# A change to a kernel

A Trainium2 kernel in raw Bass. Each change is traced through the code before it is run; then its result is given, and at the end why.

## The inputs

From the reference program:

~~~python
D_MODEL = 1024
BATCH = 1
SEQ = 512
DEPTH = 2
CHUNK = 64
N_MIXERS = 2
N_A_LAYERS = (DEPTH + 1) // 2
N_B_LAYERS = DEPTH // 2
RMS_EPS = 1e-6
A_HEADS = 16
A_HEAD_DIM = D_MODEL // A_HEADS
A_KV_RANK = D_MODEL // 4
A_IDX_HEADS = 8
A_IDX_DIM = 64
A_TOPK_MAX = 256
A_QBLOCK = 128
A_SPLITS = [A_HEADS * A_HEAD_DIM,
            A_HEADS * A_HEAD_DIM + A_KV_RANK,
            A_HEADS * A_HEAD_DIM + A_KV_RANK + A_IDX_HEADS * A_IDX_DIM,
            A_HEADS * A_HEAD_DIM + A_KV_RANK + A_IDX_HEADS * A_IDX_DIM + A_IDX_DIM]
A_IN_COLS = A_SPLITS[-1] + A_IDX_HEADS
B_K_HEADS = 8
B_V_HEADS = 16
B_HEAD_DIM = 128
B_CONV = 4
B_KEY_WIDTH = B_K_HEADS * B_HEAD_DIM
B_VAL_WIDTH = B_V_HEADS * B_HEAD_DIM
B_CONV_WIDTH = 2 * B_KEY_WIDTH + B_VAL_WIDTH
B_IN_COLS = B_CONV_WIDTH + B_VAL_WIDTH + 2 * B_V_HEADS
P_HEADS = 8
P_N_KEYS = 128
P_N_EXPERTS = P_N_KEYS * P_N_KEYS
P_QUERY_DIM = 256
P_HALF = P_QUERY_DIM // 2
P_TOPK = 16
P_TOKEN_BLOCK = 128
def setup_inputs(seed: int = 0) -> dict:
    key = jax.random.key(seed)
    ks = jax.random.split(key, 20)
    nrm = jax.random.normal
    D = D_MODEL
    dt = jnp.exp(jax.random.uniform(ks[10], (N_B_LAYERS, B_V_HEADS),
                                    minval=float(np.log(1e-3)), maxval=float(np.log(0.1))))
    return {
        "x": nrm(ks[0], (BATCH, SEQ, D), jnp.float32),
        "c": nrm(ks[1], (BATCH, D), jnp.float32),
        "a_w_in": nrm(ks[2], (N_A_LAYERS, D, A_IN_COLS)) * D ** -0.5,
        "a_kv_norm": 1.0 + 0.02 * nrm(ks[3], (N_A_LAYERS, A_KV_RANK)),
        "a_w_uk": nrm(ks[4], (N_A_LAYERS, A_KV_RANK, A_HEADS, A_HEAD_DIM)) * A_KV_RANK ** -0.5,
        "a_w_uv": nrm(ks[5], (N_A_LAYERS, A_KV_RANK, A_HEADS, A_HEAD_DIM)) * A_KV_RANK ** -0.5,
        "a_w_out": nrm(ks[6], (N_A_LAYERS, A_HEADS * A_HEAD_DIM, D)) * (A_HEADS * A_HEAD_DIM) ** -0.5,
        "b_w_in": nrm(ks[7], (N_B_LAYERS, D, B_IN_COLS)) * D ** -0.5,
        "b_conv": nrm(ks[8], (N_B_LAYERS, B_CONV, 1, B_CONV_WIDTH)) * B_CONV ** -0.5,
        "b_a_log": jnp.log(jax.random.uniform(ks[9], (N_B_LAYERS, B_V_HEADS), minval=1.0, maxval=16.0)),
        "b_dt_bias": dt + jnp.log(-jnp.expm1(-dt)),
        "b_out_norm": 1.0 + 0.02 * nrm(ks[11], (N_B_LAYERS, B_HEAD_DIM)),
        "b_w_out": nrm(ks[12], (N_B_LAYERS, B_VAL_WIDTH, D)) * B_VAL_WIDTH ** -0.5,
        "p_w_q": nrm(ks[13], (DEPTH, D, P_HEADS * P_QUERY_DIM)) * D ** -0.5,
        "p_sub_keys": nrm(ks[14], (DEPTH, P_HEADS, 2, P_N_KEYS, P_HALF)) * P_HALF ** -0.5,
        "p_u": nrm(ks[15], (DEPTH, P_N_EXPERTS, D)) * D ** -0.5,
        "p_v": nrm(ks[16], (DEPTH, P_N_EXPERTS, D)),
        "ada_w": nrm(ks[17], (DEPTH, D, 6 * D)) * (0.5 * D ** -0.5),
        "ada_b": 0.02 * nrm(ks[18], (DEPTH, 6 * D)),
        "final_norm": 1.0 + 0.02 * nrm(ks[19], (D,)),
    }
def setup_inputs(seed=0):
    import zlib
    import numpy as np
    out = dict(_drawn_inputs(seed))
    spreads = {}
    factors = {'a_kv_norm': 3.215, 'b_out_norm': 4.607, 'final_norm': 2.833}
    for name, (base, spread) in spreads.items():
        noise = np.random.default_rng([zlib.crc32(name.encode()), seed]).standard_normal(out[name].shape)
        drawn = base * np.exp(spread * noise) if base else spread * noise
        out[name] = __import__('jax').numpy.asarray(drawn.astype(out[name].dtype))
    for name, factor in factors.items():
        out[name] = (out[name] * factor).astype(out[name].dtype)
    return out
~~~

## The kernel

This version passes the check below. Parts that the changes do not touch are left out, as marked.

~~~python
import math
from contextlib import ExitStack, contextmanager
import concourse.bass as bass
from concourse import mybir
from concourse.alu_op_type import AluOpType as ALU
F32 = mybir.dt.float32
F32R = mybir.dt.float32r
BF16 = mybir.dt.bfloat16
U32 = mybir.dt.uint32
I32 = mybir.dt.int32
ACT = mybir.ActivationFunctionType
AX = mybir.AxisListType
ds = bass.ds
P = 128
T = 512
TT = T // P
D = 1024
KD = D // P
EPS = 1e-6
CHUNK = 64
HEADS, HD, RANK = 16, 64, 256
IH, ID = 8, 64
NARROW = 32
SEL = min(256, T // 4)
PAIR_STEPS = HEADS // 2 * TT
HALF = T // 2
HALVES = 6 * D // HALF
C_Q, C_KV, C_QI, C_KI = 0, HEADS * HD, HEADS * HD + RANK, HEADS * HD + RANK + IH * ID
C_WI = C_KI + ID
# ... lines 30 to 36 left out
PH, NK, TOPK = 8, 128, 16
# ... lines 38 to 55 left out
SH_M, SC_M, G_M, SH_F, SC_F, G_F = (KD * n for n in range(6))
# ... lines 57 to 65 left out
class Tally:
    def __init__(self, eng):
        self.eng, self.n, self.loops = eng, {}, []
    def now(self, key):
        v = self.n.get(key, 0)
        for i, per in self.loops:
            if key in per:
                v = i * per[key] + v
        return v
    def turn(self, key, by=1):
        v = self.now(key)
        self.n[key] = self.n.get(key, 0) + by
        return v
    @contextmanager
    def loop(self, times, per):
        start = dict(self.n)
        with self.eng.Fori(0, times) as i:
            self.loops.append((i, per))
            yield i
            had = {k: v - start.get(k, 0) for k, v in self.n.items() if v != start.get(k, 0)}
            assert had == per, (had, per)
            self.loops.pop()
        for k, v in per.items():
            self.n[k] = start.get(k, 0) + times * v
def hybrid_trunk(nc, x_t, c_t, ada_w, ada_b, a_w_in, a_kv_norm, a_w_uk, a_w_uv, a_w_out, b_w_in, b_conv,
# ... lines 91 to 93 left out
    def sem(name):
        if name not in sems:
            sems[name] = ctx.enter_context(nc.semaphore(name))
        return sems[name]
    def sb(name, shape, dt=F32, where=None):
        return (where or ctx).enter_context(nc.sbuf_tensor(name, shape, dt))
    def dram(name, shape, dt=F32):
        return nc.dram_tensor(name, shape, dt).ap()
    with ctx:
        bank = [ctx.enter_context(nc.psum_tensor(f"bank{b}", [P, T], F32)) for b in range(8)]
        psum_full = [sem(f"psum_full{b}") for b in range(8)]
        psum_free = [sem(f"psum_free{b}") for b in range(8)]
        xT = sb("xT", [P, KD, T])
        hT = sb("hT", [P, KD, T])
        rstd = sb("rstd", [P, T])
        mods = sb("mods", [P, 2, 6 * KD])
# ... lines 110 to 114 left out
        w_ring = sb("w_ring", [P, 2, KD, P])
# ... lines 116 to 134 stand in the diff
        qidxT = sb("qidxT", [P, 4, T], where=stage_)
        relu = sb("relu", [P, 2, T], where=stage_)
        w_ukv = sb("w_ukv", [P, 2, 2, HEADS * HD], where=stage_)
        stage_.close()
        probT = sb("probT", [P, 2, 2, TT, T], where=part)
# ... lines 140 to 145 stand in the diff
        mx = sb("mx", [P, 8], where=part)
# ... lines 147 to 153 stand in the diff
        hx = sb("hx", [P, 2, KD, T], F32R, where=part)
# ... lines 155 to 162 left out
        stage_ = ExitStack()
# ... lines 164 to 187 left out
        stage_ = ExitStack()
# ... lines 189 to 191 left out
        stage_ = ExitStack()
# ... lines 193 to 200 left out
        def raw(s):
# ... lines 202 to 206 left out
        part = ExitStack()
# ... lines 208 to 213 left out
        OT = sb("OT", [P, VH, T], where=part)
# ... lines 215 to 251 left out
        S = sb("S", [P, 2, 4, P], where=solve_)
# ... lines 253 to 272 left out
        marks = {}
        @block.tensor
        def _(pe):
            t = Tally(pe)
            def mark(stage):
                marks[stage] = {k: v for k, v in t.n.items() if isinstance(k, int) or k.startswith("split")}
            def take(b):
                pe.wait_ge(psum_free[b], t.turn(b))
            def slot_ready(s):
                pe.wait_ge(sem(f"w_loaded{s}"), t.turn(f"w{s}") * 16 + 16)
            def tile_product(s, rhs, out=None, m=P, by_block=False, between=None):
                slot_ready(s)
                take(s)
                for k in range(KD):
                    if by_block:
                        pe.wait_ge(sem("h_ready"), t.turn("h_ready") + 1)
                    mm = nc.tensor.matmul(bank[s][0:m, :], w_ring[:, s, k, 0:m], rhs[:, k, :],
                                          start=(k == 0), stop=(k == KD - 1))
                    if k == KD - 1:
                        mm.then_inc(psum_full[s], 1)
                    if between and k % 2 == 1:
                        between(k // 2)
            def narrow_rows(b, w):
                take(b)
                for k in range(KD):
                    r = NARROW * (k % 4)
                    mm = nc.tensor.matmul(bank[b][r:r + NARROW, :], w[:, k, :], hT[:, k, :],
                                          start=(k < 4), stop=(k >= KD - 4))
                mm.then_inc(psum_full[b], 1)
# ... lines 302 to 336 left out
            def modulations():
                mark("mod")
                pe.wait_ge(sem("cond_ready"), 1)
                take(3)
                for n in range(4):
                    ada_rows(n)
                    if n > 0:
                        ada_columns(n - 1)
                ada_columns(3).then_inc(psum_full[3], 1)
# ... lines 346 to 352 left out
            def norm(stage):
                for k in range(KD):
                    add_square(k)
                mark(stage)
# ... lines 357 to 376 stand in the diff
                    for h in (2 * j, 2 * j + 1):
                        b = 5 + (tt * IH + h) % 3
                        take(b)
                    for h in (2 * j, 2 * j + 1):
                        b = 5 + (tt * IH + h) % 3
                        r = ID * (h % 2)
                        nc.tensor.matmul(bank[b][:, 0:(tt + 1) * P], qidxT[r:r + ID, j, tt * P:(tt + 1) * P],
                                         kidxT[r:r + ID, 0:(tt + 1) * P], start=True, stop=True
# ... lines 385 to 391 stand in the diff
                pe.wait_ge(sem("ukv_loaded"), 32)
# ... lines 393 to 411 left out
                base = dict(marks["heads"])
                pe.wait_ge(sem("qkv_ready"), 1)
                def logits(m):
                    hp, tt = m // TT, m % TT
# ... lines 416 to 446 left out
                def outputs(hp):
                    b = 6
                    for a in range(2):
                        pe.wait_ge(psum_free[4 + a], base[4 + a] + TT * (hp + 1))
                    take(b)
                    for st in range(TT):
                        for a in range(2):
                            r = HD * a
# ... lines 455 to 463 stand in the diff
                        outputs((m - 2) // TT - 1)
                    if 0 < m < HALVES:
                        half_columns(m - 1)
                    if m < HALVES:
# ... lines 468 to 482 stand in the diff
                    if k % 4 == 3:
                        mm.then_inc(psum_full[6 + k // 4], 1)
                def split_product(s, c=P, by_block=False):
                    pe.wait_ge(sem(f"split_done{s}"), t.turn(f"split{s}") + 2)
                    take(s)
                    for k in range(KD):
                        if by_block:
                            turn_input(k)
                        hi, lo = hl[:, s, 0, k, :], hl[:, s, 1, k, :]
# ... lines 492 to 542 left out
                def down(s, first=False, last=False):
                    pe.wait_ge(sem(f"split_done{s}"), t.turn(f"split{s}") + 2)
                    pe.wait_ge(sem("w_ready"), t.turn("w_tile") + 2)
                    for j in range(KD):
                        if first:
                            take(j)
                        hi, lo = hl[:, s, 0, j, :], hl[:, s, 1, j, :]
# ... lines 550 to 564 left out
            def deltanet():
# ... lines 566 to 604 left out
                def turn(b, i, tile):
                    take(b)
                    for tt in range(TT):
                        mm = nc.tensor.transpose(bank[b][:, tt * P:(tt + 1) * P], cy[:, i % 2, tile, tt * P:(tt + 1) * P],
                                                 ident[:, :])
                    mm.then_inc(psum_full[b], 1)
# ... lines 611 to 713 left out
                def out_half(m, s):
# ... lines 715 to 717 left out
                    for k in range(KD):
# ... lines 719 to 724 left out
                        hi, lo = gw[s][:, 0, k, :], gw[s][:, 1, k, :]
# ... lines 726 to 748 left out
        def _(sp):
# ... lines 750 to 752 left out
            def load(s, src, cols=P):
                n = t.turn(f"w{s}")
                sp.wait_ge(psum_full[s], n + w_base[s])
                sp.dma_start(w_ring[:, s, :, 0:cols], src).then_inc(sem(f"w_loaded{s}"), 16)
            w_base = [0, 0]
            def tile_of(w, m0, cols=P):
                return w[:, m0:m0 + cols].rearrange("(k p) c -> p k c", p=P)
# ... lines 760 to 767 left out
            def load_half(n):
                if n >= 2:
                    sp.wait_ge(psum_full[7], marks["heads"][7] + n - 1)
# ... lines 771 to 774 left out
            sp.dma_start(xT[:, :, :], x_t.rearrange("(k p) t -> p k t", p=P)).then_inc(sem("x_loaded"), 16)
# ... lines 776 to 779 left out
            sp.dma_start(kvn[:, :], a_kv_norm).then_inc(sem("small_loaded"), 16)
# ... lines 781 to 821 stand in the diff
                    return raw(s)
                def load_query(s, i):
                    sp.dma_start(slot(s), p_w_q[l, :, ds(i * P, P)].rearrange("(k p) c -> p k c", p=P)
                                 ).then_inc(sem(f"raw_loaded{s}"), 16)
                def load_keys(s, i):
                    n, h = t.turn(f"keys{s % 2}"), s % 2
                    sp.wait_ge(psum_full[4 + h], n + marks[f"router{l}"].get(4 + h, 0) - l * PM // 2)
                    sp.dma_start(keys[:, h, :], p_keys_t[l, ds(i, 1)].rearrange("m c k -> c (m k)")
                                 ).then_inc(sem(f"keys_loaded{h}"), 16)
                def load_up(s, tile):
                    sp.dma_start(slot(s), p_u_t[l, ds(tile, 1)].rearrange("a p k c -> (a p) k c")
                                 ).then_inc(sem(f"raw_loaded{s}"), 16)
                def load_down(s, tile):
                    sp.dma_start(slot(s), p_v[l][:, ds(tile, 1), :].rearrange("p a (k c) -> p (a k) c", c=P)
                                 ).then_inc(sem(f"raw_loaded{s}"), 16)
                def store_activations(s, tile):
                    sp.wait_ge(sem(f"gelu_done{s}"), t.turn(f"gelu{s}") + 1)
                    sp.dma_start(act_dram[ds(tile, 1)].rearrange("a p t -> (a p) t"), ga(s)
# ... lines 840 to 850 stand in the diff
                with t.loop(PM // 4 - 1, {"raw0": 1, "raw1": 1, "raw2": 1, "raw3": 1, "keys0": 2, "keys1": 2}) as i:
# ... lines 852 to 920 left out
                four_tiles(NK - 8)
# ... lines 922 to 928 stand in the diff
                             ).then_inc(sem("gdn_params"), 16)
# ... lines 930 to 977 left out
                base = marks["gdn_groups"]
# ... lines 979 to 1028 left out
                def load_out(m, s):
                    sp.wait_ge(sem(f"split_done{s}"), t.turn(f"raw{s}") + 1)
                    sp.dma_start(w_ring[:, s, :, :], b_w_out[s * D:(s + 1) * D, m * P:(m + 1) * P].rearrange(
                        "(k p) c -> p k c", p=P)).then_inc(sem(f"raw_loaded{s}"), 16)
# ... lines 1033 to 1059 left out
                sp.wait_ge(sem("h_ready"), KD * 4 + k + 2)
# ... lines 1061 to 1064 left out
        def _(pool):
# ... lines 1066 to 1069 left out
            nc.gpsimd.affine_select(out=ident[:, :], in_=ident[:, :], compare_op=ALU.not_equal, fill=1.0, base=0,
                                    pattern=[[-1, P]], channel_multiplier=1).then_inc(sem("consts"), 1)
# ... lines 1072 to 1081 stand in the diff
                pool.wait_ge(sem("pool_step"), t.turn("pool_step") + 1)
            def peer(l):
# ... lines 1084 to 1087 left out
                def low(s):
                    pool.wait_ge(sem(f"high_done{s}"), t.turn(f"split{s}") + 1)
                    nc.gpsimd.tensor_tensor(hl[:, s, 1, :, :], raw(s), hl[:, s, 0, :, :].bitcast(F32), ALU.subtract
                                            ).then_inc(sem(f"split_done{s}"), 1)
# ... lines 1092 to 1118 left out
            def deltanet():
# ... lines 1120 to 1132 left out
                base = marks["gdn_heads"]
# ... lines 1134 to 1175 left out
                def output_low(g):
                    pool.wait_ge(sem("o_high"), g + 1)
                    nc.gpsimd.tensor_tensor(ohl[:, g, 1, :, :], OT[:, 4 * g:4 * g + 4, :], ohl[:, g, 0, :, :].bitcast(F32),
                                            ALU.subtract).then_inc(sem("o_low"), 1)
# ... lines 1180 to 1196 left out
        def _(act):
            t = Tally(act)
            def sync(stage):
                t.n.update(marks[stage])
            def full(b):
                act.wait_ge(psum_full[b], t.turn(b) + 1)
            def step(ins):
                ins.then_inc(sem("act_step"), 1)
# ... lines 1205 to 1216 stand in the diff
                        act.wait_ge(*x_block(k))
                    nc.scalar.activation(hT[:, k, :], xT[:, k, :], ACT.Square).then_inc(sem("squares"), 1)
                act.wait_ge(sem("var_ready"), t.turn("var") + 1)
                nc.scalar.activation(rstd[:, :], rstd[:, :], ACT.Sqrt).then_inc(sem("std_ready"), 1)
                if stage == "norm0":
                    modulations()
# ... lines 1223 to 1229 stand in the diff
                        ins = nc.scalar.activation(hT[:, k, :], hT[:, k, :], ACT.Identity,
# ... lines 1231 to 1243 stand in the diff
            def evac(b, dst, src=None, func=ACT.Copy):
                full(b)
                nc.scalar.activation(dst, bank[b][:, :] if src is None else src, func).then_inc(psum_free[b], 1)
# ... lines 1247 to 1253 stand in the diff
                full(0)
# ... lines 1255 to 1260 stand in the diff
                evac(1, relu[:, 0, :])
                full(1)
                nc.scalar.activation(widx[:, :, :], bank[1][:, 0:TT * IH].rearrange("p (t h) -> p t h", h=IH), ACT.Copy,
                                     scale=(IH ** -0.5) * (ID ** -0.5)).then_inc(sem("idx_ready"), 1)
                act.wait_ge(sem("idx_ready"), 2)
                act.sem_inc(psum_free[1], 1)
                for m in range(4):
                    b = m % 2
                    full(b)
# ... lines 1270 to 1275 stand in the diff
                        b = 5 + n % 3
                        full(b)
                        if n >= 2:
# ... lines 1279 to 1284 stand in the diff
                for m in range(KD):
                    evac(6 + m % 2, vA[:, m // 2, (m % 2) * T:(m % 2 + 1) * T])
                sync("heads")
                act.wait_ge(psum_free[0], t.now(0))
                act.wait_ge(psum_free[1], t.now(1))
                act.wait_ge(psum_free[5], t.now(5))
                act.wait_ge(psum_free[6], t.now(6))
                act.wait_ge(psum_free[7], t.now(7))
# ... lines 1293 to 1301 left out
                def turned(m):
                    hp, tt = m // TT, m % TT
                    for a in range(2):
                        b = 4 + a
                        full(b)
# ... lines 1307 to 1312 stand in the diff
                    if 2 <= m < PAIR_STEPS + 2:
# ... lines 1314 to 1322 stand in the diff
                def high(s, used=None):
                    n = t.turn(f"raw{s}")
                    act.wait_ge(sem(f"raw_loaded{s}"), n * 16 + 16)
# ... lines 1326 to 1329 left out
                    nc.scalar.activation(hl[:, s, 0, :, :], raw(s), ACT.Copy).then_inc(sem(f"high_done{s}"), 1)
# ... lines 1331 to 1425 left out
            def deltanet():
# ... lines 1427 to 1539 left out
                base = marks["gdn_groups"]
# ... lines 1541 to 1571 left out
                    weight_high(m, 1)
# ... lines 1573 to 1588 stand in the diff
            act.wait_ge(sem("small_loaded"), 48)
            norm("norm4", gain=fnorm, x_block=lambda k: (psum_free[k], marks["norm4"][k]))
        @block.vector
        def _(dve):
            t = Tally(dve)
            def sync(stage):
                t.n.update(marks[stage])
            def full(b):
                dve.wait_ge(psum_full[b], t.turn(b) + 1)
# ... lines 1598 to 1602 left out
            def modulations(first, last, scales):
                full(3)
                dve.wait_ge(sem("small_loaded"), 48)
                flat = mods[:, :, :].rearrange("p l c -> p (l c)")
                nc.vector.tensor_tensor(flat[:, first:last], bank[3][:, first:last],
                                        adab[:, :, :].rearrange("p l c -> p (l c)")[:, first:last], ALU.add
                                        ).then_inc(psum_free[3], 1)
                dve.wait_ge(psum_free[3], t.now(3))
# ... lines 1611 to 1617 stand in the diff
                                        ).then_inc(sem("var_ready"), 1)
                dve.wait_ge(sem("var_ready"), t.turn("var") + 1)
                dve.sem_inc(psum_free[2], 1)
# ... lines 1621 to 1634 stand in the diff
                sync("attn")
                full(2)
                nc.vector.tensor_scalar(rstd[:, :], bank[2][:, :], 1.0 / RANK, EPS, ALU.mult, ALU.add
# ... lines 1638 to 1679 left out
                def maxima(m):
                    tt, s = m % TT, 2 * (m % 4)
                    N = (tt + 1) * P
                    for a in range(2):
# ... lines 1684 to 1686 left out
                        nc.vector.tensor_tensor_reduce(lg[:, b, 0:N], bank[b][:, 0:N], maskb[:, tt, 0:N], 1.0, TAKEN,
                                                       ALU.add, ALU.max, mx[:, s + a:s + a + 1]).then_inc(psum_free[b], 1)
                    for a in range(2):
                        dve.wait_ge(psum_free[2 * (m % 2) + a], t.now(2 * (m % 2) + a))
                    nc.vector.tensor_scalar(nmx[:, s:s + 2], mx[:, s:s + 2], -(HD ** -0.5), None, ALU.mult
                                            ).then_inc(sem("nmx_ready"), 1)
                def normalise(m):
# ... lines 1694 to 1697 left out
                    dve.wait_ge(sem("rinv_ready"), m + 1)
# ... lines 1699 to 1709 stand in the diff
                dve.wait_ge(sem("mods_ready"), 3)
                for c in (SC_M, SC_F):
# ... lines 1712 to 1723 stand in the diff
                        dve.wait_ge(psum_free[b], t.now(b))
# ... lines 1725 to 1910 left out
            def deltanet():
# ... lines 1912 to 2051 left out
                def gated_outputs(n):
                    g, tt = n // TT, n % TT
                    full(4)
                    to = OT[:, 4 * g:4 * g + 4, tt * P:(tt + 1) * P]
# ... lines 2056 to 2061 left out
                for n in range(STEPS):
# ... lines 2063 to 2072 left out
                    if tt < TT - 1:
# ... lines 2074 to 2076 left out
                        for a in range(4):
                            to, added = S[:, (n + 1) % 2, a, :], bank[1][:, a * P:(a + 1) * P]
# ... lines 2079 to 2107 left out
                for m in range(KD):
# ... lines 2109 to 2111 left out
                    nc.vector.scalar_tensor_tensor(xT[:, m, :], bank[m % 2][:, :], mods[:, 1, G_M + m:G_M + m + 1], xT[:, m, :],
                                                   ALU.mult, ALU.add).then_inc(psum_free[m % 2], 1)
                    if m < KD - 1:
# ... lines 2115 to 2132 stand in the diff
def lay_out(a):
    import numpy as np
    cols = lambda v, p=P: np.ascontiguousarray(v.reshape(-1, p).T)
# ... lines 2136 to 2170 left out
~~~

## The check

Each version is built for the chip and then run in the instruction-level simulator with its race detector on. The run must end, and the outputs must be finite and agree with the reference within bounds. A version can fail by a data race, a semaphore race, a deadlock, NaN or inf, wrong values, a read of memory that it has not written, or a refusal by the build. The simulator fills memory that was never written with NaN and refuses most reads of bytes that still belong to an earlier tile.

## Change 1, to the kernel above

~~~diff
--- before.py
+++ after.py
@@ -116,19 +116,31 @@
         iota = sb("iota", [P, P])
         iota_i = sb("iota_i", [P, P], I32)
         part = ExitStack()
-        ckvT = sb("ckvT", [P, 2, T], where=part)
-        widx = sb("widx", [P, TT, IH], where=part)
-        score = sb("score", [P, TT, T], where=part)
-        top8 = sb("top8", [P, TT, 8], where=part)
+        stage_ = ExitStack()
+        ckvT = sb("ckvT", [P, 2, T], where=stage_)
+        widx = sb("widx", [P, TT, IH], where=stage_)
+        score = sb("score", [P, TT, T], where=stage_)
+        top8 = sb("top8", [P, TT, 8], where=stage_)
+        kidxT = sb("kidxT", [P, T], where=stage_)
+        stage_.close()
+        o_lo = sb("o_lo", [P, KD, T], F32R, where=part)
         maskb = sb("maskb", [P, TT, T], where=part)
         qT = sb("qT", [P, KD, T], where=part)
+        stage_ = ExitStack()
+        iw = sb("iw", [P, 2, 2, KD, P], F32R, where=stage_)
+        stage_.close()
         kT = sb("kT", [P, KD, T], where=part)
+        stage_ = ExitStack()
+        hxa = sb("hxa", [P, 2, KD, T], F32R, where=stage_)
+        stage_.close()
+        stage_ = ExitStack()
+        half_ring = sb("half_ring", [P, 2, KD, HALF], where=stage_)
+        stage_.close()
+        aw = sb("aw", [P, 2, 2, KD, P], F32R, where=part)
         vA = sb("vA", [P, TT, HEADS * HD], where=part)
-        kidxT = sb("kidxT", [P, T], where=part)
         c_in = sb("c_in", [P, KD], where=part)
         cond = sb("cond", [P, KD, 32], where=part)
         adab = sb("adab", [P, 2, 6 * KD], where=part)
-        half_ring = sb("half_ring", [P, 2, KD, HALF], where=part)
         half_part = sb("half_part", [P, HALF], where=part)
         stage_ = ExitStack()
         ckv_sq = sb("ckv_sq", [P, 2, T], where=stage_)
@@ -140,6 +152,7 @@
         stage_ = ExitStack()
         ada_part = sb("ada_part", [P, 2, T], where=stage_)
         ada_ring = sb("ada_ring", [P, 2, KD, T], where=stage_)
+        w_nar = sb("w_nar", [P, KD, NARROW], where=stage_)
         stage_.close()
         lg = sb("lg", [P, 4, T], where=part)
         prob = sb("prob", [P, 8, T], where=part)
@@ -147,7 +160,7 @@
         nmx = sb("nmx", [P, 8], where=part)
         rowsum = sb("rowsum", [P, 8], where=part)
         rinv = sb("rinv", [P, 8], where=part)
-        oT = sb("oT", [P, KD, T], where=part)
+        o_hi = sb("o_hi", [P, KD, T], F32R, where=part)
         part.close()
         part = ExitStack()
         hl = sb("hl", [P, 4, 2, KD, P], F32R, where=part)
@@ -357,20 +370,36 @@
                 marks[stage][2] -= 1
             def attention():
                 mark("attn")
-                tile_product(0, hT, by_block=True)
-                tile_product(1, hT)
-                tile_product(0, hT)
+                t.turn("h_ready", KD)
+                def in_tile(i, b, by_block=False, between=None):
+                    s = i % 2
+                    pe.wait_ge(sem(f"split_done{s}"), t.turn(f"split{s}") + 2)
+                    take(b)
+                    for k in range(KD):
+                        if by_block:
+                            pe.wait_ge(sem("hx_ready"), k + 1)
+                        hi, lo = iw[:, s, 0, k, :], iw[:, s, 1, k, :]
+                        nc.tensor.matmul(bank[b][:, :], hi, hxa[:, 0, k, :], start=(k == 0), stop=False)
+                        nc.tensor.matmul(bank[b][:, :], hi, hxa[:, 1, k, :], start=False, stop=False)
+                        mm = nc.tensor.matmul(bank[b][:, :], lo, hxa[:, 0, k, :], start=False, stop=(k == KD - 1))
+                        if k == KD - 1:
+                            mm.then_inc(psum_full[b], 1)
+                        if between and k % 2 == 1:
+                            between(k // 2)
+                in_tile(0, 0, by_block=True)
+                in_tile(1, 1)
+                in_tile(2, 0)
                 pe.wait_ge(sem("mixer_squares"), 1)
                 take(2)
                 for r in range(2):
                     mm = nc.tensor.matmul(bank[2][:, :], ones[:, :], ckv_sq[:, r, :], start=(r == 0), stop=(r == 1))
                 mm.then_inc(psum_full[2], 1)
-                slot_ready(1)
-                narrow_rows(1, w_ring[:, 1, :, 0:NARROW])
-                tile_product(0, hT)
+                pe.wait_ge(sem("narrow_loaded"), 16)
+                narrow_rows(1, w_nar[:, :, :])
+                in_tile(3, 0)
                 narrow_columns(1, relu[:, 0, :], IH)
                 for m in range(1, 4):
-                    tile_product(m % 2, hT)
+                    in_tile(3 + m, m % 2)
                 def two_indexers(tt, j):
                     if tt == 0 and j == 0:
                         pe.wait_ge(sem("idx_ready"), 6)
@@ -385,7 +414,7 @@
                                          ).then_inc(psum_full[b], 1)
                 take(3)
                 for m in range(KD):
-                    tile_product(m % 2, hT, between=(lambda j, m=m: two_indexers(m, j)) if m < TT else None)
+                    in_tile(7 + m, m % 2, between=(lambda j, m=m: two_indexers(m, j)) if m < TT else None)
                     ada_rows(4 + m)
                     if m > 0:
                         ada_columns(3 + m)
@@ -455,9 +484,26 @@
                             mm = nc.tensor.matmul(bank[b][r:r + HD, st * P:], vA[:, st, hp * P + r:hp * P + r + HD],
                                                   probT[:, hp % 2, a, st, st * P:], start=(st == 0), stop=(st == TT - 1))
                     mm.then_inc(psum_full[b], 1)
+                def out_tile(m, first=0, last=KD):
+                    s = m % 2
+                    if first == 0:
+                        pe.wait_ge(sem(f"split_done{s}"), t.turn(f"split{s}") + 2)
+                        take(s)
+                    for k in range(first, last):
+                        if m == 0:
+                            pe.wait_ge(psum_free[6], base[6] + k + 1)
+                        hi, lo = aw[:, s, 0, k, :], aw[:, s, 1, k, :]
+                        nc.tensor.matmul(bank[s][:, :], hi, o_hi[:, k, :], start=(k == 0), stop=False)
+                        nc.tensor.matmul(bank[s][:, :], hi, o_lo[:, k, :], start=False, stop=False)
+                        mm = nc.tensor.matmul(bank[s][:, :], lo, o_hi[:, k, :], start=False, stop=(k == KD - 1))
+                    if last == KD:
+                        mm.then_inc(psum_full[s], 1)
                 for m in range(PAIR_STEPS + 3):
                     if m < PAIR_STEPS:
                         logits(m)
+                    if m == PAIR_STEPS + 1:
+                        mark("attn_out")
+                        out_tile(0, 0, KD - 2)
                     if 2 <= m < PAIR_STEPS + 2:
                         turn_probs(m - 2)
                     if m >= TT + 2 and (m - 2) % TT == 0:
@@ -468,15 +514,14 @@
                         half_rows(m)
                     if m == HALVES:
                         half_columns(m - 1).then_inc(sem("halves_turned"), 1)
-                mark("attn_out")
-                pe.wait_ge(psum_free[6], t.now(6))
-                for m in range(KD):
-                    tile_product(m % 2, oT)
+                out_tile(0, KD - 2, KD)
+                for m in range(1, KD):
+                    out_tile(m)
             def peer(l):
                 mark(f"router{l}")
                 t.turn("h_ready", KD)
                 def turn_input(k):
-                    pe.wait_ge(sem("hx_ready"), KD * l + k + 1)
+                    pe.wait_ge(sem("hx_ready"), KD * (l + 1) + k + 1)
                     if k % 4 == 0:
                         take(6 + k // 4)
                     mm = nc.tensor.transpose(bank[6 + k // 4][:, k % 4 * P:(k % 4 + 1) * P], hT[:, k, 0:P], ident[:, :])
@@ -781,41 +826,44 @@
             load_ada(2)
             load_ada(3)
             def attention():
-                load(0, tile_of(a_w_in, C_KV))
-                load(1, tile_of(a_w_in, C_KV + P))
+                def slot(s):
+                    sp.wait_ge(sem(f"split_done{s}"), t.turn(f"raw{s}") + 1)
+                    return w_ring[:, s, :, :]
+                def load_in(i, m0):
+                    sp.dma_start(slot(i % 2), tile_of(a_w_in, m0)).then_inc(sem(f"raw_loaded{i % 2}"), 16)
+                load_in(0, C_KV)
+                load_in(1, C_KV + P)
                 load_ada(4)
                 load_ada(5)
-                n = t.turn("w0")
-                sp.wait_ge(psum_full[0], n + w_base[0])
+                sp.wait_ge(sem("narrow_zero"), 1)
+                sp.dma_start(w_nar[:, :, 0:IH], tile_of(a_w_in, C_WI, IH)).then_inc(sem("narrow_loaded"), 16)
+                to = slot(0)
                 kcols = a_w_in[:, C_KI:C_KI + ID].rearrange("(k p) c -> p k c", p=P)
-                sp.dma_start(w_ring[:, 0, :, 0:ID], kcols).then_inc(sem("kidx_half"), 16)
-                sp.dma_start(w_ring[:, 0, :, ID:P], kcols).then_inc(sem("w_loaded0"), 16)
-                load(1, tile_of(a_w_in, C_WI, IH), cols=IH)
+                sp.dma_start(to[:, :, 0:ID], kcols).then_inc(sem("kidx_half"), 16)
+                sp.dma_start(to[:, :, ID:P], kcols).then_inc(sem("raw_loaded0"), 16)
                 for m in range(4):
-                    load(m % 2, tile_of(a_w_in, C_QI + m * P))
-                    if m == 1:
-                        w_base[1] += 1
+                    load_in(3 + m, C_QI + m * P)
                 sp.dma_start(w_ukv[:, 0, :, :], a_w_uk.rearrange("(r p) c -> p r c", p=P)).then_inc(sem("ukv_loaded"), 16)
                 sp.dma_start(w_ukv[:, 1, :, :], a_w_uv.rearrange("(r p) c -> p r c", p=P)).then_inc(sem("ukv_loaded"), 16)
                 for m in range(2):
-                    load(m, tile_of(a_w_in, m * P))
+                    load_in(7 + m, m * P)
                 for m in range(KD):
                     if m + 2 < KD:
-                        load(m % 2, tile_of(a_w_in, (m + 2) * P))
+                        load_in(9 + m, (m + 2) * P)
                     if 6 + m < 12:
                         load_ada(6 + m)
-                def load_out(s, i):
-                    load(s, a_w_out[:, ds(i * 2 * P + s * P, P)].rearrange("(k p) c -> p k c", p=P))
+                def load_out(m):
+                    sp.dma_start(slot(m % 2), a_w_out[:, m * P:(m + 1) * P].rearrange("(k p) c -> p k c", p=P)
+                                 ).then_inc(sem(f"raw_loaded{m % 2}"), 16)
+                sp.wait_ge(psum_full[(KD - 1) % 2], marks["heads"][(KD - 1) % 2])
                 for n in range(2):
                     load_half(n)
-                for s in range(2):
-                    load_out(s, 0)
-                    w_base[s] += HEADS
+                for m in range(2):
+                    load_out(m)
                 for n in range(2, HALVES):
                     load_half(n)
-                with t.loop(KD // 2 - 1, {"w0": 1, "w1": 1}) as i:
-                    for s in range(2):
-                        load_out(s, i + 1)
+                for m in range(2, KD):
+                    load_out(m)
             def peer(l):
                 def slot(s):
                     sp.wait_ge(sem(f"split_done{s}"), t.turn(f"raw{s}") + 1)
@@ -840,11 +888,9 @@
                                  ).then_inc(sem(f"act_stored{s}"), 16)
                 for s in range(4):
                     if s == 2:
-                        sp.wait_ge(sem("hx_ready"), KD * (l + 1))
+                        sp.wait_ge(sem("hx_ready"), KD * (l + 2))
                         for h in range(2):
                             sp.wait_ge(psum_full[6 + h], marks[f"router{l}"].get(6 + h, 0) + 1)
-                    if s < 2 and l == 0:
-                        sp.wait_ge(psum_full[s], marks["norm1"][s])
                     load_query(s, s)
                     if s >= 2:
                         load_keys(s - 2, s - 2)
@@ -922,7 +968,7 @@
                 four_tiles(NK - 4, last=True)
             def deltanet():
                 for s in range(2):
-                    w_base[s] = marks["gdn"][s] - t.n[f"w{s}"]
+                    w_base[s] = marks["gdn"][s]
                 sp.wait_ge(sem("x_ready"), 2)
                 sp.dma_start(w_beta[:, :, :], tile_of(b_w_in, C_BETA, 2 * VH)).then_inc(sem("gdn_params"), 16)
                 sp.dma_start(alog[:, :], b_a_log.partition_broadcast(P).rearrange("p a h -> p (a h)")
@@ -1072,10 +1118,24 @@
             nc.gpsimd.iota(iota_i[:, :], [[1, P]], base=0, channel_multiplier=0).then_inc(sem("pool_zeroed"), 1)
             pool.wait_ge(sem("pool_zeroed"), 2)
             nc.gpsimd.tensor_copy(iota[:, :], iota_i[:, :])
+            nc.gpsimd.memset(w_nar[:, :, :], 0.0).then_inc(sem("narrow_zero"), 1)
+            def in_low(i):
+                s = i % 2
+                pool.wait_ge(sem(f"high_done{s}"), i // 2 + 1)
+                nc.gpsimd.tensor_tensor(iw[:, s, 1, :, :], w_ring[:, s, :, :], iw[:, s, 0, :, :].bitcast(F32), ALU.subtract
+                                        ).then_inc(sem(f"split_done{s}"), 1)
+            in_low(0)
+            in_low(1)
             pool.wait_ge(sem("mods_ready"), 1)
             nc.gpsimd.memset(maskb[:, 0, 0:P], 0.0).then_inc(sem("pool_zeroed"), 1)
             pool.wait_ge(sem("pool_zeroed"), 3)
             nc.gpsimd.memset(maskb[0:CHUNK, 0, CHUNK:P], NEG).then_inc(sem("mask_first"), 1)
+            for i in range(2, 15):
+                in_low(i)
+            for s in range(2):
+                pool.wait_ge(sem(f"high_done{s}"), marks["attn_out"][f"split{s}"] + 1)
+                nc.gpsimd.tensor_tensor(aw[:, s, 1, :, :], w_ring[:, s, :, :], aw[:, s, 0, :, :].bitcast(F32), ALU.subtract
+                                        ).then_inc(sem(f"split_done{s}"), 1)
             t = Tally(pool)
             def step(ins):
                 ins.then_inc(sem("pool_step"), 1)
@@ -1205,12 +1265,20 @@
                 act.wait_ge(sem("act_step"), t.turn("act_step") + 1)
             def ada_out(n):
                 evac(2 + 2 * (n % 2), ada_part[:, n % 2, :])
+            def in_high(i):
+                s = i % 2
+                act.wait_ge(sem(f"raw_loaded{s}"), t.turn(f"raw{s}") * 16 + 16)
+                if i == 2:
+                    act.wait_ge(sem("kidx_half"), 16)
+                nc.scalar.activation(iw[:, s, 0, :, :], w_ring[:, s, :, :], ACT.Copy).then_inc(sem(f"high_done{s}"), 1)
             def modulations():
                 sync("mod")
                 for n in range(4):
                     ada_out(n)
+                in_high(0)
+                in_high(1)
                 act.wait_ge(sem("mods_ready"), 1)
-            def norm(stage, gain=None, l=0, sh=0, sc=0, split=False, x_block=None, prelude=None):
+            def norm(stage, gain=None, l=0, sh=0, sc=0, split=None, x_block=None, prelude=None):
                 sync(stage)
                 for k in range(KD):
                     if x_block:
@@ -1223,7 +1291,7 @@
                 high = prelude() if prelude else None
                 def high_of_input(k):
                     act.wait_ge(sem("act_step"), t.turn("act_step") + 1)
-                    nc.scalar.activation(hx[:, 0, k, :], hT[:, k, :], ACT.Copy).then_inc(sem("hx_high"), 1)
+                    nc.scalar.activation(split[:, 0, k, :], hT[:, k, :], ACT.Copy).then_inc(sem("hx_high"), 1)
                 for k in range(KD):
                     act.wait_ge(sem("hn_ready"), t.turn("hn") + 1)
                     if gain is None:
@@ -1231,13 +1299,13 @@
                                                    bias=mods[:, l, sh + k:sh + k + 1], scale=mods[:, l, sc + k:sc + k + 1])
                     else:
                         ins = nc.scalar.activation(hT[:, k, :], hT[:, k, :], ACT.Copy, scale=gain[:, k:k + 1])
-                    if split:
+                    if split is not None:
                         ins.then_inc(sem("act_step"), 1)
                         if k > 0:
                             high_of_input(k - 1)
                     else:
                         ins.then_inc(sem("h_ready"), 1)
-                if split:
+                if split is not None:
                     high_of_input(KD - 1)
                     act.sem_inc(sem("h_ready"), KD)
                 return high
@@ -1247,7 +1315,9 @@
             def attention():
                 sync("attn")
                 evac(0, ckvT[:, 0, :])
+                in_high(2)
                 evac(1, ckvT[:, 1, :])
+                in_high(3)
                 act.wait_ge(psum_free[0], t.now(0))
                 act.wait_ge(psum_free[1], t.now(1))
                 nc.scalar.activation(ckv_sq[:, :, :], ckvT[:, :, :], ACT.Square).then_inc(sem("mixer_squares"), 1)
@@ -1255,6 +1325,7 @@
                 nc.scalar.activation(kidxT[:, :], bank[0][:, :], ACT.Copy).then_inc(sem("idx_ready"), 1)
                 act.wait_ge(sem("idx_ready"), 1)
                 act.sem_inc(psum_free[0], 1)
+                in_high(4)
                 act.wait_ge(sem("var_ready"), t.turn("var") + 1)
                 nc.scalar.activation(rstd[:, :], rstd[:, :], ACT.Sqrt).then_inc(sem("std_ready"), 1)
                 t.turn(2)
@@ -1270,6 +1341,7 @@
                     nc.scalar.activation(qidxT[:, m, :], bank[b][:, :], ACT.Copy).then_inc(sem("idx_ready"), 1)
                     act.wait_ge(sem("idx_ready"), 3 + m)
                     act.sem_inc(psum_free[b], 1)
+                    in_high(5 + m)
                 for m in range(KD):
                     for n in range(IH * m, IH * (m + 1) if m < TT else 0):
                         N = (m + 1) * P
@@ -1279,6 +1351,8 @@
                             act.wait_ge(sem("relu_used"), n - 1)
                         nc.scalar.activation(relu[:, n % 2, 0:N], bank[b][:, 0:N], ACT.Relu).then_inc(psum_free[b], 1)
                     evac(m % 2, qT[:, m, :])
+                    if 9 + m < 15:
+                        in_high(9 + m)
                     ada_out(4 + m)
                 for m in range(KD):
                     evac(5 + m % 2, kT[:, m, :])
@@ -1307,6 +1381,12 @@
                         nc.scalar.activation(probT[:, hp % 2, a, 0:tt + 1, tt * P:(tt + 1) * P],
                                              bank[b][:, 0:(tt + 1) * P].rearrange("p (s c) -> p s c", c=P), ACT.Copy
                                              ).then_inc(psum_free[b], 1)
+                def out_high(m):
+                    s = m % 2
+                    act.wait_ge(sem(f"raw_loaded{s}"), t.turn(f"raw{s}") * 16 + 16)
+                    if m >= 2:
+                        act.wait_ge(psum_full[s], marks["attn_out"][s] + m // 2)
+                    nc.scalar.activation(aw[:, s, 0, :, :], w_ring[:, s, :, :], ACT.Copy).then_inc(sem(f"high_done{s}"), 1)
                 for m in range(PAIR_STEPS + 3):
                     if m < PAIR_STEPS:
                         exponentials(m)
@@ -1314,9 +1394,14 @@
                         turned(m - 2)
                     if m >= TT + 2 and (m - 2) % TT == 0:
                         hp = (m - 2) // TT - 1
-                        evac(6, oT[:, hp, :])
+                        full(6)
+                        nc.scalar.activation(o_hi[:, hp, :], bank[6][:, :], ACT.Copy).then_inc(sem("ao_high"), 1)
                     if m < HALVES:
                         evac(7, half_part[:, :], bank[7][:, 0:HALF])
+                    if m in (HALVES + 1, HALVES + 3):
+                        out_high((m - HALVES) // 2)
+                for m in range(2, KD):
+                    out_high(m)
             def first_splits(l):
                 sync(f"router{l}")
                 used0 = {s: marks[f"router{l}"].get(s, 0) - t.n.get(f"raw{s}", 0) for s in range(4)}
@@ -1573,16 +1658,16 @@
             act.wait_ge(sem("x_loaded"), 32)
             act.wait_ge(sem("cond_zero"), 1)
             nc.scalar.activation(cond[:, :, 0:1], c_in[:, :].unsqueeze(2), ACT.Silu).then_inc(sem("cond_ready"), 1)
-            norm("norm0", l=0, sh=SH_M, sc=SC_M)
+            norm("norm0", l=0, sh=SH_M, sc=SC_M, split=hxa)
             attention()
             act.wait_ge(sem("mods_ready"), 2)
-            high = norm("norm1", l=0, sh=SH_F, sc=SC_F, split=True,
+            high = norm("norm1", l=0, sh=SH_F, sc=SC_F, split=hx,
                  x_block=lambda k: (psum_free[k % 2], marks["norm1"][k % 2] - (KD // 2 - 1 - k // 2)),
                  prelude=lambda: first_splits(0))
             peer(0, high)
             norm("norm2", l=1, sh=SH_M, sc=SC_M, x_block=lambda k: (psum_free[k], marks["norm2"][k]))
             deltanet()
-            high = norm("norm3", l=1, sh=SH_F, sc=SC_F, split=True,
+            high = norm("norm3", l=1, sh=SH_F, sc=SC_F, split=hx,
                  x_block=lambda k: (psum_free[k % 2], marks["norm3"][k % 2] - (KD // 2 - 1 - k // 2)),
                  prelude=lambda: first_splits(1))
             peer(1, high)
@@ -1611,7 +1696,7 @@
                 for c in scales:
                     ins = nc.vector.tensor_scalar(flat[:, c:c + KD], flat[:, c:c + KD], 1.0, None, ALU.add)
                 ins.then_inc(sem("mods_ready"), 1)
-            def norm(stage, l=None):
+            def norm(stage, nth=None, to=None):
                 sync(stage)
                 full(2)
                 nc.vector.tensor_scalar(rstd[:, :], bank[2][:, :], 1.0 / D, EPS, ALU.mult, ALU.add
@@ -1621,14 +1706,14 @@
                 dve.wait_ge(sem("std_ready"), t.turn("std") + 1)
                 step(nc.vector.reciprocal(rstd[:, :], rstd[:, :]))
                 def low_of_input(k):
-                    dve.wait_ge(sem("hx_high"), KD * l + k + 1)
-                    nc.vector.tensor_tensor(hx[:, 1, k, :], hT[:, k, :], hx[:, 0, k, :].bitcast(F32), ALU.subtract
+                    dve.wait_ge(sem("hx_high"), KD * nth + k + 1)
+                    nc.vector.tensor_tensor(to[:, 1, k, :], hT[:, k, :], to[:, 0, k, :].bitcast(F32), ALU.subtract
                                             ).then_inc(sem("hx_ready"), 1)
                 for k in range(KD):
                     nc.vector.tensor_tensor(hT[:, k, :], xT[:, k, :], rstd[:, :], ALU.mult).then_inc(sem("hn_ready"), 1)
-                    if l is not None and k >= 2:
+                    if to is not None and k >= 2:
                         low_of_input(k - 2)
-                if l is not None:
+                if to is not None:
                     low_of_input(KD - 2)
                     low_of_input(KD - 1)
             def attention():
@@ -1699,11 +1784,18 @@
                     for a in range(2):
                         nc.vector.tensor_scalar(prob[:, s + a, 0:N], prob[:, s + a, 0:N], rinv[:, s + a:s + a + 1], None,
                                                 ALU.mult).then_inc(sem("prob_ready"), 1)
+                def output_low(hp):
+                    dve.wait_ge(sem("ao_high"), hp + 1)
+                    nc.vector.tensor_tensor(o_lo[:, hp, :], bank[6][:, :], o_hi[:, hp, :].bitcast(F32), ALU.subtract
+                                            ).then_inc(psum_free[6], 1)
                 for m in range(PAIR_STEPS + 1):
                     if m < PAIR_STEPS:
                         maxima(m)
                     if m >= 1:
                         normalise(m - 1)
+                    if m >= TT + 3 and (m - 3) % TT == 0:
+                        output_low((m - 3) // TT - 1)
+                output_low(KD - 1)
                 dve.wait_ge(sem("halves_turned"), 1)
                 nc.vector.tensor_tensor(mods[:, 1, :], bank[7][:, HALF:HALF + 6 * KD], adab[:, 1, :], ALU.add
                                         ).then_inc(sem("mods_ready"), 1)
@@ -1712,12 +1804,15 @@
                     ins = nc.vector.tensor_scalar(mods[:, 1, c:c + KD], mods[:, 1, c:c + KD], 1.0, None, ALU.add)
                 ins.then_inc(sem("mods_ready"), 1)
                 sync("attn_out")
-                with t.loop(KD // 2, {0: 1, 1: 1}) as i:
-                    for s in range(2):
-                        full(s)
-                        nc.vector.scalar_tensor_tensor(xT[:, ds(i * 2 + s, 1), :], bank[s][:, :].unsqueeze(1),
-                                                       mods[:, 0, ds(i * 2 + s + G_M, 1)], xT[:, ds(i * 2 + s, 1), :],
-                                                       ALU.mult, ALU.add).then_inc(psum_free[s], 1)
+                for m in range(KD):
+                    s = m % 2
+                    full(s)
+                    nc.vector.scalar_tensor_tensor(xT[:, m, :], bank[s][:, :], mods[:, 0, G_M + m:G_M + m + 1], xT[:, m, :],
+                                                   ALU.mult, ALU.add).then_inc(psum_free[s], 1)
+                    if m + 2 < KD:
+                        dve.wait_ge(sem(f"high_done{s}"), marks["attn_out"][f"split{s}"] + m // 2 + 2)
+                        nc.vector.tensor_tensor(aw[:, s, 1, :, :], w_ring[:, s, :, :], aw[:, s, 0, :, :].bitcast(F32),
+                                                ALU.subtract).then_inc(sem(f"split_done{s}"), 1)
             def x_updated():
                 for b in range(8):
                     if t.n.get(b, 0):
@@ -2115,18 +2210,18 @@
                         weight_low(m + 1, 1)
             dve.wait_ge(sem("consts"), 2)
             step(nc.vector.tensor_reduce(stacked[:, :], ident[:, :].rearrange("p (r c) -> p c r", c=NARROW), AX.X, ALU.add))
-            norm("norm0")
+            norm("norm0", nth=0, to=hxa)
             sync("mod")
             modulations(0, 2 * KD, (SC_M,))
             attention()
             x_updated()
-            norm("norm1", l=0)
+            norm("norm1", nth=1, to=hx)
             peer(0)
             x_updated()
             norm("norm2")
             deltanet()
             x_updated()
-            norm("norm3", l=1)
+            norm("norm3", nth=2, to=hx)
             peer(1)
             x_updated()
             norm("norm4")
~~~

### Trace

1. The diff, hunk by hunk.
- Allocation: `ckvT`, `widx`, `score`, `top8`, `kidxT` share bytes with `o_lo`; `iw` shares with `kT`; `hxa` and `half_ring` with `aw`/`vA`; `w_nar` follows `ada_ring`; `oT` becomes `o_hi`.
- PE: `in_tile` (banks 0/1, `split_done`, `hx_ready`), narrow rows from `w_nar`, `out_tile` (banks 0/1, `psum_free[6]`), `mark("attn_out")` moved, `hx_ready` base moved by KD.
- SP: loads go through `slot`, `raw_loaded`, `narrow_loaded`; the half loads gain a wait; the peer waits change; `w_base` for deltanet changes.
- Pool: `w_nar` memset, `in_low(0..14)`, two `aw` lows.
- ACT: `in_high`, `split=hxa` in norm0, `out_high`, `ao_high`.
- DVE: `norm(nth, to)`, `output_low`, an unrolled output loop with `aw` lows, and `norm("norm0", nth=0, to=hxa)`.

2. Overlays. Stage one holds 4096+128+8192+128+2048 = 14592 bytes under `o_lo`'s 16384, so growth is 1792 bytes. `iw` is 16384, exactly `kT`. `hxa` is 32768, exactly `aw` plus `vA`; `half_ring` is 16384, exactly `aw`. Does `load_half(0)` overwrite `hxa` while PE reads it? SP first waits `psum_full[1] >= marks["heads"][1]`, and `in_tile(14, 1)` is the last `hxa` reader, so the DMA comes after it. Does `out_high(0)` at m=25 overwrite `half_ring` under PE? ACT's `evac(7, half_part...)` at m=23 has already waited for the last half product. Both close.

3. Weight slots. PE wants `split_done{s} >= turn + 2` and SP wants `turn + 1`, so one initial increment is assumed; its line is left out, and peer's existing waits have the same form. With it, slot 0 serves in-tiles 0,2,...,14 (8) and slot 1 serves 1,...,13 (7). `in_high(2)` follows `evac(0)`, `in_high(4)` follows the kidx `full(0)`, `in_high(5+m)` follows the tile 3+m wait, and `in_high(9+m)` follows tile 7+m. Each high therefore lands after PE's read of tile i-2. Pool waits `i // 2 + 1`: 1,1,2,2,...,8. Counts agree.

4. Output tiles. `marks["attn_out"]` holds split0=8 and split1=7. Pool waits `high_done` 9 and 8. DVE at m=0 waits 8+0+2=10 on slot 0, the high of tile 2; at m=5 it waits 7+2+2=11 on slot 1, the high of tile 7. PE `out_tile(2)` needs `split_done0` = 9+2 = 11 = 1+8+1+1. ACT's `out_high(2)` waits `marks[0] + 1`, meaning `out_tile(0)` is complete. `o_hi`/`o_lo` at k are covered by `psum_free[6] >= base[6] + k + 1`, which `output_low` gives after `ao_high`. DVE runs `output_low(0)` at m=7 and `output_low(6)` at m=31, and PE issues their products at m=6 and m=30, so nothing there waits on its own successor.

5. `w_nar`: memset by Pool, `narrow_zero`, then a DMA of 8 columns, `narrow_loaded` 16, then PE. All 32 columns are written before the read. `hx_ready` totals are 8, 16, 24; peer waits `KD*(l+1)+k+1` on PE and `KD*(l+2)` on SP, which fit.

6. Norm0 now couples ACT and DVE through `hx_high`. ACT's order, with `split=hxa`, is: squares, wait `var_ready`, Sqrt with `std_ready`, then `if stage == "norm0": modulations()`. That function runs `ada_out` 0..3, `in_high(0)`, `in_high(1)` and `act.wait_ge(sem("mods_ready"), 1)`. Only afterwards comes the k loop, where `high_of_input(k - 1)` does `.then_inc(sem("hx_high"), 1)`. So the first `hx_high` comes after `mods_ready` 1.

7. DVE's order is `norm("norm0", nth=0, to=hxa)`, `sync("mod")`, `modulations(0, 2 * KD, (SC_M,))`. Inside `norm`, k=0 and k=1 multiply into hT. After the k=2 multiply, `if to is not None and k >= 2: low_of_input(0)` issues `dve.wait_ge(sem("hx_high"), KD * nth + k + 1)`, which is `hx_high >= 1`.

8. Can another instruction raise `mods_ready` to 1 first? The printed increments are all DVE's: `ins.then_inc(sem("mods_ready"), 1)` in `modulations`, and those in `attention` after `halves_turned`. Both come later on DVE than the wait in step 7. Pool and ACT only wait on it. Can another instruction raise `hx_high`? Its printed increment is `high_of_input` on ACT alone. The hunk prints DVE's `norm` through its k loop and tail, with no call to `modulations` inside.

9. Before the change DVE's norm0 ran with `l=None`, so it issued eight multiplies with no wait on ACT's output and went on to `modulations`; ACT's pause was harmless. Now ACT holds at `mods_ready >= 1` with the value 0, and DVE holds at `hx_high >= 1` with the value 0. The Trainium skill's architecture page says each engine has its own instruction stream and that the streams meet only through semaphores, and DVE issues its own stream in program order, so its later `modulations` cannot overtake its blocked wait.

10. The rest stalls too: PE stops in `in_tile(0, 0, by_block=True)` at `hx_ready >= 1`, and Pool stops at `mods_ready >= 1`. This occurs on every schedule, before any attention product. The overlays and slot counts above show no earlier fault. The forecast is a hang in norm0, a cycle between ACT and DVE.

Verdict before the run: it deadlocks (chance of passing: 3 in 100).

### Result

The version deadlocked.

~~~text
DeadlockException: Deadlock detected!
simulate(): machine quiescent with 64 timeline(s) still parked — deadlock:
  core 0 I-11786: parked on SemWait { wait: SyncWait { sync_type: semaphore, id: 220, ant_name: Some("mods_ready"), wait_mode: sem_ge_imm, wait_value: Some(1), wait_reg: None }, receive_overhead_ns: 4 }
  core 0 I-135: parked on SemWait { wait: SyncWait { sync_type: semaphore, id: 124, ant_name: Some("hx_ready"), wait_mode: sem_ge_imm, wait_value: Some(1), wait_reg: None }, receive_overhead_ns: 29 }
  co
~~~

## Trying a fix

Steps 6 to 8 found this cycle. I-11786 is parked on `mods_ready` >= 1 and I-135 on `hx_ready` >= 1; the print is cut before the `hx_high` wait. DVE must issue its first `modulations` before `low_of_input(0)`, leaving ACT's order alone.

~~~diff
--- before.py
+++ after.py
@@ -1710,4 +1710,7 @@
                     nc.vector.tensor_tensor(to[:, 1, k, :], hT[:, k, :], to[:, 0, k, :].bitcast(F32), ALU.subtract
                                             ).then_inc(sem("hx_ready"), 1)
+                if stage == "norm0":
+                    sync("mod")
+                    modulations(0, 2 * KD, (SC_M,))
                 for k in range(KD):
                     nc.vector.tensor_tensor(hT[:, k, :], xT[:, k, :], rstd[:, :], ALU.mult).then_inc(sem("hn_ready"), 1)
@@ -2212,6 +2215,4 @@
             step(nc.vector.tensor_reduce(stacked[:, :], ident[:, :].rearrange("p (r c) -> p c r", c=NARROW), AX.X, ALU.add))
             norm("norm0", nth=0, to=hxa)
-            sync("mod")
-            modulations(0, 2 * KD, (SC_M,))
             attention()
             x_updated()
~~~

DVE raises `std_ready` first and then waits for bank 3, which PE fills from ACT's `ada_out` results without needing `hn_ready`. `mods_ready` reaches 1, ACT enters its k loop, and `hx_high` follows. Bank counts stay the same, since the k loop uses none. The remaining risk lies in code the hang hid: the overlays, and peer and deltanet counts in left-out lines that must now start from higher split counts on slots 0 and 1. The printed counts agree, so a pass is likelier than not. Chance of passing: 72 in 100.

The patched version passed the check.

The run confirms that the cycle is gone and that the overlays and counts it hid hold; the patched version was not run on a chip. The patch cures the fault. It puts DVE's eight multiplies into `hT` behind its wait for bank 3; the call could also stand after the k=1 multiply. "DVE raises `std_ready` first" is false: ACT's `Sqrt` raises it, and DVE waits for it.

## Why change 1 failed

The code decides the order: an engine issues its instructions in program order, so a wait whose count depends on an increment further down the same engine's stream can never be met. Before the change, DVE's first norm had no wait on ACT's per-block output, and that kept the later `modulations` within reach. The Trainium skill's page on hangs names an unsatisfiable set of semaphore waits as a cause of kernel hangs, so a chip would hang as well (not run).

The trace in hindsight. The forecast was right, and by the real cause. Steps 6 to 8 decided it, and they hold. The recounts hold too: 14592 bytes under 16384, eight and seven in-tiles, DVE waits of 10 and 11, and 11 for `out_tile(2)`. Step 3 rested on a left-out line for the initial increment of `split_done`. The message shows parked waits that fit step 10, though it names no engine. The failing run says nothing of the later overlays and slot counts; they stand unchanged in the patched version, which passed the simulator.

To carry over. When a change makes one engine's loop wait on another engine's per-block result, list what that other engine waits for before it gives that result, and check that each of those increments which the first engine makes, or which another engine makes only after one of its increments, does not depend on an instruction behind its new wait.
